# A change to a kernel

A Trainium2 kernel in raw Bass. Each change is traced through the code before it is run; then its result is given, and at the end why.

## The inputs

From the reference program:

~~~python
D_MODEL = 1024
BATCH = 1
SEQ = 512
DEPTH = 1
DEC_BATCH = 8
DEC_SEQ = 16
PAST_LEN = 256
CHUNK = 64
Q_BLOCK = 128
MLSTM_WIDTH = D_MODEL // 2
DIFF_WIDTH = D_MODEL - MLSTM_WIDTH
MLSTM_V_DIM = 128
MLSTM_QK_DIM = MLSTM_V_DIM // 2
N_MLSTM_HEADS = MLSTM_WIDTH // MLSTM_V_DIM
DIFF_V_DIM = 128
DIFF_QK_DIM = DIFF_V_DIM // 2
N_DIFF_HEADS = DIFF_WIDTH // DIFF_V_DIM
ROPE_DIM = DIFF_QK_DIM // 4
ROPE_THETA = 500000.0
D_FF = 2816
N_ADA = 9
NORM_EPS = 1e-6
PROJ_SIZES = (N_MLSTM_HEADS * MLSTM_QK_DIM, N_MLSTM_HEADS * MLSTM_QK_DIM, N_MLSTM_HEADS * MLSTM_V_DIM,
              MLSTM_WIDTH, N_MLSTM_HEADS, N_MLSTM_HEADS,
              N_DIFF_HEADS * 2 * DIFF_QK_DIM, N_DIFF_HEADS * 2 * DIFF_QK_DIM, N_DIFF_HEADS * DIFF_V_DIM)
kernel_name = 'hybrid_mlstm_diffattn_streaming_step'
_drawn_inputs = setup_inputs
def setup_inputs(seed: int = 0) -> dict:
    key = jax.random.key(seed)
    ks = jax.random.split(key, 24)
    f32 = jnp.float32
    def nrm(k, shape, s):
        return jax.random.normal(k, shape, f32) * s
    return {
        'x_prompt': nrm(ks[0], (BATCH, SEQ, D_MODEL), 1.0),
        'x_sample': nrm(ks[1], (DEC_BATCH, DEC_SEQ, D_MODEL), 1.0),
        'cache_k': nrm(ks[2], (DEPTH, DEC_BATCH, PAST_LEN, N_DIFF_HEADS, 2 * DIFF_QK_DIM), 1.0),
        'cache_v': nrm(ks[3], (DEPTH, DEC_BATCH, PAST_LEN, N_DIFF_HEADS, DIFF_V_DIM), 1.0),
        'state_C': nrm(ks[4], (DEPTH, DEC_BATCH, N_MLSTM_HEADS, MLSTM_V_DIM, MLSTM_QK_DIM), 0.3),
        'state_n': nrm(ks[5], (DEPTH, DEC_BATCH, N_MLSTM_HEADS, MLSTM_QK_DIM), 1.0),
        'state_m': nrm(ks[6], (DEPTH, DEC_BATCH, N_MLSTM_HEADS), 0.5),
        'c_prompt': nrm(ks[7], (BATCH, D_MODEL), 1.0),
        'c_sample': nrm(ks[8], (DEC_BATCH, D_MODEL), 1.0),
        'w_ada': nrm(ks[9], (DEPTH, D_MODEL, N_ADA * D_MODEL), D_MODEL ** -0.5),
        'b_ada': nrm(ks[10], (DEPTH, N_ADA * D_MODEL), 0.01),
        'g_norm': 1.0 + nrm(ks[11], (DEPTH, 6, D_MODEL), 0.05),
        'w_ffn1_in': nrm(ks[12], (DEPTH, D_MODEL, 2 * D_FF), D_MODEL ** -0.5),
        'w_ffn1_out': nrm(ks[13], (DEPTH, D_FF, D_MODEL), D_FF ** -0.5),
        'w_in': nrm(ks[14], (DEPTH, D_MODEL, PROJ_WIDTH), D_MODEL ** -0.5),
        'b_igate': nrm(ks[15], (DEPTH, N_MLSTM_HEADS), 0.1),
        'b_fgate': jnp.linspace(3.0, 6.0, N_MLSTM_HEADS, dtype=f32)[None, :] + nrm(ks[16], (DEPTH, N_MLSTM_HEADS), 0.1),
        'g_mlstm': 1.0 + nrm(ks[17], (DEPTH, N_MLSTM_HEADS, MLSTM_V_DIM), 0.05),
        'g_diff': 1.0 + nrm(ks[18], (DEPTH, N_DIFF_HEADS, DIFF_V_DIM), 0.05),
        'lambda_qk': nrm(ks[19], (DEPTH, 4, DIFF_QK_DIM), 0.1),
        'w_out': nrm(ks[20], (DEPTH, D_MODEL, D_MODEL), D_MODEL ** -0.5),
        'w_ffn2_in': nrm(ks[21], (DEPTH, D_MODEL, 2 * D_FF), D_MODEL ** -0.5),
        'w_ffn2_out': nrm(ks[22], (DEPTH, D_FF, D_MODEL), D_FF ** -0.5),
    }
def setup_inputs(seed=0):
    import zlib
    import numpy as np
    out = dict(_drawn_inputs(seed))
    spreads = {}
    factors = {'b_igate': 8.0, 'g_mlstm': 4.234, 'g_diff': 2.87}
    for name, (base, spread) in spreads.items():
        noise = np.random.default_rng([zlib.crc32(name.encode()), seed]).standard_normal(out[name].shape)
        drawn = base * np.exp(spread * noise) if base else spread * noise
        out[name] = __import__('jax').numpy.asarray(drawn.astype(out[name].dtype))
    for name, factor in factors.items():
        out[name] = (out[name] * factor).astype(out[name].dtype)
    return out
~~~

## The kernel

This version passes the check below. Parts that the changes do not touch are left out, as marked.

~~~python
from contextlib import ExitStack
import concourse.bass as bass
from concourse import mybir
P = 128
D = 1024
KT = D // P
SEQ, DB, DS, PAST = 512, 8, 16, 256
TOK = SEQ + DB * DS
NT = TOK // P
NTP = SEQ // P
HALF = TOK // 2
DFF = 2816
FT = DFF // P
NADA = 9
NB = 1 + DB
HM = HD = 4
DQ, DV = 64, 128
# ... lines 18 to 21 left out
UNIT = 2048
ADA_COLS = UNIT // KT
ADA_UNITS = NADA * D // ADA_COLS
ADA_FIRST = 2 * D // ADA_COLS // 2
ADA_OUT = ADA_UNITS - 2 * ADA_FIRST - FT
OUT_TURNS = FT // 2
# ... lines 28 to 30 left out
_c = 0
def _col(n):
# ... lines 33 to 41 stand in the diff
    c = np.zeros((P, CW), np.float32)
    i = np.arange(P)
    c[:, CI:CI + P] = np.eye(P)
# ... lines 45 to 67 left out
def chain(eng, done):
    count = [0]
# ... lines 70 to 84 left out
KB = 1024
def build(nc, i, o):
    with ExitStack() as ctx:
        base = (nc.sbuf_base + 31) // 32 * 32
        def at(name, off, shape, dt=F32):
            return nc.alloc_sbuf_tensor_at(name, shape, dt, offset=base + off)
        def sem(name):
            return ctx.enter_context(nc.semaphore(name))
        X = at("resid", 0, [P, NT, D])
        HTH = at("h_t_hi", 20 * KB, [P, KT, TOK], F32R)
# ... lines 95 to 100 stand in the diff
        CON = at("const", FIX, [P, CW])
        off = FIX + CW * 4
# ... lines 103 to 117 left out
        SCA = fixed("scale_t", [P, KT, NB])
# ... lines 119 to 121 left out
        AROW = fixed("mod_rows", [P, 2, ADA_COLS])
        SS = fixed("sum_squares", [P, 3, NT])
        RS = fixed("rstd", [P, 2, NT])
# ... lines 125 to 145 left out
        XN = at("x_norm", 138 * KB, [P, NT, D])
# ... lines 147 to 166 left out
        DVT = at("dv", M0, [P, NT, 512]); M0 += 10 * KB
# ... lines 168 to 199 left out
        A0 = 20 * KB
# ... lines 201 to 211 stand in the diff
        OB = at("out_b", B0, [P, DB, DV]); B0 += 4 * KB
        PS_ = at("probs_s", B0, [P, 2, PAST + DS]); B0 += 2 * KB + 128
# ... lines 214 to 224 left out
        PS = ctx.enter_context(nc.psum_tensor("ps", [P, 8, 512], F32))
        ident = CON[:, CI:CI + P]
        small_landed = sem("small_landed")
# ... lines 228 to 231 left out
        e_landed = [sem(f"e_landed{s}") for s in range(2)]
        e_mm = sem("e_mm")
        e_row = sem("e_row")
        e_tr = sem("e_tr")
        e_mod = sem("e_mod")
# ... lines 237 to 241 left out
        f_landed = [sem(f"f_landed{s}") for s in range(2)]
# ... lines 243 to 245 left out
        w_lo = sem("w_parts_lo")
        u_lo = sem("w_up_odd_lo")
# ... lines 248 to 253 left out
        l_landed = [sem(f"l_landed{s}") for s in range(2)]
# ... lines 255 to 258 left out
        y_copied = sem("y_copied")
# ... lines 260 to 263 left out
        y_sq = sem("y_sq")
        y_ms = sem("y_ms")
        y_rstd = sem("y_rstd")
        x_new = sem("x_new")
        x_sq = sem("x_sq")
        x_ms = sem("x_ms")
        x_rstd = sem("x_rstd")
        x_norm = sem("x_norm")
        x_tr = sem("x_tr")
        sca_ready = sem("sca_ready")
        v_p = sem("v_p")
        v_s = sem("v_s")
# ... lines 276 to 279 left out
        g_landed = [sem(f"g_landed{s}") for s in range(2)]
        g_hi = [sem(f"g_hi{s}") for s in range(2)]
        g_lo = [sem(f"g_lo{s}") for s in range(2)]
# ... lines 283 to 285 left out
        g_bank = sem("g_bank")
# ... lines 287 to 298 left out
        gb_landed = sem("gb_landed")
# ... lines 300 to 318 left out
        m_hn = sem("m_hn")
# ... lines 320 to 334 left out
        p_tr = sem("p_tr")
        p_t = sem("p_t")
        p_o = sem("p_o")
        p_copied = sem("p_copied")
        kc_landed = [sem(f"kc_landed{s}") for s in range(3)]
        vc_landed = [sem(f"vc_landed{s}") for s in range(3)]
# ... lines 341 to 344 left out
        s_ktr = sem("s_ktr")
# ... lines 346 to 351 left out
        s_o = sem("s_o")
# ... lines 353 to 367 left out
        ffn_in = [i[n].rearrange("l (k p) n -> p (l k) n", p=P) for n in ("w_ffn1_in", "w_ffn2_in")]
        ffn_out = [i[n].rearrange("l f n -> (l f) n") for n in ("w_ffn1_out", "w_ffn2_out")]
        w_in = i["w_in"].rearrange("l (k p) n -> p (l k) n", p=P)
        w_o = i["w_out"].rearrange("l (k p) n -> p (l k) n", p=P)
# ... lines 372 to 374 left out
        k_cache = i["cache_k"].rearrange("l b (k p) h d -> p (l b) k (h d)", p=P)
        v_cache = i["cache_v"].rearrange("l b (k p) h d -> p (l b) k (h d)", p=P)
        def unit_view(flat):
            return flat.rearrange("p (k n) -> p k n", k=KT)
# ... lines 379 to 385 stand in the diff
        def w_source(j, q):
# ... lines 387 to 396 stand in the diff
        PRODUCTS = [(0, 0, 0), (3, 5, 1), (4, 4, 2), (1, 1, 3), (5, 3, 4), (2, 6, 6), (6, 2, 7)]
# ... lines 398 to 407 left out
        def out_view(T, s, q=0):
            return T[:, q, s * 1024:(s + 1) * 1024]
        LATE = (OUT_TURNS + 1) // 2
        def out_act(T, s, group, q=0):
            return T[:, s, 0:2 * P] if q else T[:, s, OUT_COLS[group]]
        def act_tile(T, s, t, q=0):
            at0 = (t - OUT_TILES[1][0] if q else t) * P
            return T[:, s, at0:at0 + P]
        def out_landed(s, t, f, group):
# ... lines 417 to 423 stand in the diff
        def out_bank(t, half):
            return (0, 1, 2, 3, 4, 6, 5, 7, 0, 1)[2 * t + half]
# ... lines 426 to 438 stand in the diff
        def sample_transposed(k):
            return PS[:, 7, :].rearrange("p (b h q) -> p h b q", h=HD, q=DS) if k else PS[:, 7, :].rearrange("p (j t) -> p j t", j=4)
# ... lines 441 to 447 stand in the diff
            sp.dma_start(BG[0:6 * KT, 1, :], i["g_norm"].rearrange("l g (k p) -> (l g k) p", p=P)).then_inc(small_landed, 16)
            sp.dma_start(X[:, 0:NTP, :], x_p).then_inc(x_landed, 16)
            sp.dma_start(X[:, NTP, :], x_s).then_inc(x_landed, 16)
            def ada_load(n):
# ... lines 452 to 464 stand in the diff
                    ffn_in_load(0, r + 2, 0)
                    sp.wait_ge(u_lo, r + 2)
                    ffn_in_load(0, r + 2, 1)
                    ada_load(r + 2)
                sp.wait_ge(w_s4, REG)
                sp.wait_ge(u_lo, FT)
            def ffn_in_loads_second():
# ... lines 472 to 476 left out
                for m in range(4, FT):
                    used = REG + m - 4
# ... lines 479 to 496 left out
            def ffn_out_loads(f):
                for half in range(2):
# ... lines 499 to 510 left out
                    else:
                        for t in range(OUT_TURNS):
# ... lines 513 to 515 left out
                            for s in range(2):
                                if t != 1:
                                    used = n - 1 if t == 0 else n - 2
# ... lines 519 to 521 left out
                    if half == 0:
                        sp.wait_ge(f_act, (f + 1) * FT)
                        if f:
                            sp.wait_ge(x_spilled, 16 * NT)
                        for t in range(ADA_OUT, OUT_TURNS):
                            turn(t)
                            tile = t - ADA_OUT
                            if tile < NT:
                                back = x_spill[:, tile, :] if f else x_p[:, tile, :] if tile < NTP else x_s
# ... lines 531 to 536 stand in the diff
                sp.wait_ge(g_bank, 7 * NT)
# ... lines 538 to 549 left out
            with nc.allow_non_contiguous_dma(reason="a few numbers"):
                sp.dma_start(WSR[:, 0:DB], i["state_m"].rearrange("l b h -> (l h) b")).then_inc(gb_landed, 16)
                sp.dma_start(WSR[:, 8:9], i["b_igate"].rearrange("l h -> h l")).then_inc(gb_landed, 16)
                sp.dma_start(WSR[:, 9:10], i["b_fgate"].rearrange("l h -> h l")).then_inc(gb_landed, 16)
            sp.wait_ge(a_mm, FT + ADA_OUT)
            for s in range(2):
                sp.wait_ge(k_hi[s], 4 * OUT_TURNS)
                sp.wait_ge(k_lo[s], 4 * OUT_TURNS)
            for g, (name, c0, n) in enumerate(GROUPS):
                if g == 1:
# ... lines 560 to 565 stand in the diff
                    sp.wait_ge(g_lo[s], g)
                    v = grp_view(RAW, s, n)
                    if g == 0:
                        sp.dma_start(v[:, :, 0:256], w[:, 4 * s:4 * s + 4, 0:256]).then_inc(g_landed[s], 16)
                        with nc.allow_non_contiguous_dma(reason="the gates' few columns"):
# ... lines 571 to 595 stand in the diff
            sp.wait_ge(g_lo[1], len(GROUPS))
            for s in range(2):
                ffn_in_load(1, 1, s, 1)
            for t in range(NT):
                sp.wait_ge(x_new, NT + t + 1)
                sp.dma_start(x_spill[:, t, :], X[:, t, :]).then_inc(x_spilled, 16)
# ... lines 602 to 609 left out
        def _(act):
# ... lines 611 to 615 left out
            def norm_rows(p):
                for t in range(NT):
                    if p == 0:
                        act.wait_ge(x_landed, 32)
                    else:
                        act.wait_ge(x_new, (p - 1) * NT + t + 1)
                    act.activation(XN[:, t, :], X[:, t, :], ACT.Square, accum_out=SS[:, 0, t:t + 1]).then_inc(x_sq, 1)
                act.wait_ge(x_ms, rows_roots(p, 0))
                act.activation(RS[:, 0, :], SS[:, 0, :], ACT.Sqrt).then_inc(x_rstd, 1)
                act.wait_ge(x_rstd, rows_roots(p, 0))
                for t in range(NT - 2, NT):
                    act.activation(XN[:, t, :], X[:, t, :], ACT.Copy, scale=RS[:, 0, t:t + 1]).then_inc(x_norm, 1)
# ... lines 628 to 700 left out
            def ffn_turn(f, r, ada, ahead=None):
                first = isinstance(r, int) and r == f * REG
                if not first:
                    silu(1, r - 1, 7)
                    act.wait_ge(f_up, 7 * r - 4)
                weight_hi(6, f, r)
                act.wait_ge(f_p, 7 * r + 4 * (f + 1) + 1)
                act.activation(P1S[:, :], PS[:, 0, 0:HALF], ACT.Copy).then_inc(f_cp, 1)
                if ahead:
                    weight_hi(0, f, r + 1, ahead)
                silu(0, r, 3)
                if ahead:
                    weight_hi(1, f, r + 1, ahead)
                if ada:
                    ada_row(r + 2)
                if ahead:
                    for j in (5, 3, 4, 2):
                        weight_hi(j, f, r + 1, ahead)
            def ffn_in(f, ada):
# ... lines 720 to 732 left out
                if ada:
                    ada_row(1)
                weight_hi(2, f, f * REG, place(f, 2))
# ... lines 736 to 742 stand in the diff
                            ffn_turn(1, n * 2 + (REG - 1 + q), ada, (q, n + 1))
                ffn_turn(f, (f + 1) * REG - 1, ada)
# ... lines 745 to 747 left out
            def out_hi(s, t, f, group):
# ... lines 749 to 752 left out
                act.activation(out_view(WH, s, q), out_view(RAW, s, q), ACT.Copy).then_inc(k_hi[s], 1)
                cols = OUT_COLS[group]
                act.activation(out_act(ASTH, s, group, q), ACTT[:, bass.ds(2 * t + s, 1), cols].rearrange("p a n -> p (a n)"), ACT.Copy).then_inc(k_hi[s], 1)
            def roots_table():
                act.activation(WARM[:, :], CON[:, CONE:CONE + 1], ACT.Sqrt)
            def gate_evac(r, js):
# ... lines 759 to 767 stand in the diff
                for half in range(2):
                    if t in (2, 4) and half:
                        act.wait_ge(k_mm[1], OUT_TURNS * (2 * f + group + 1))
                    else:
                        act.wait_ge(out_done, 8 * f + 2 * t + half + 1 - group)
                    act.activation(Y[:, t, half * 512:(half + 1) * 512], PS[:, out_bank(t, half), :], ACT.Square,
                                   accum_out=SS[:, 1 + half, t:t + 1]).then_inc(y_sq, 1)
# ... lines 775 to 785 stand in the diff
                    if isinstance(t, int) and t == 0:
# ... lines 787 to 990 left out
            for k in range(KT):
                if k == 2:
                    act.wait_ge(hd_ms, 2)
                    act.activation(HRB[:, :], HRB[:, :], ACT.Sqrt, scale=(1.0 - LAM_INIT) ** 2).then_inc(hd_rstd, 1)
                act.wait_ge(hh_tr, k + 1)
                if k % 4 == 0:
                    act.activation(sample_heads(HTH, k), sample_transposed(k), ACT.Copy)
                act.activation(HTH[:, k, 0:SEQ], PS[:, 5 + k % 2, :], ACT.Copy).then_inc(hh_hi, 1)
# ... lines 999 to 1013 stand in the diff
            ffn_out(1)
        @block.tensor
        def _(pe):
            def mm(out, lhsT, rhs, start=True, stop=True):
                return pe.matmul(out, lhsT, rhs, start=start, stop=stop)
            pe.wait_ge(small_landed, 16 * 5)
# ... lines 1020 to 1027 left out
            def ada_strips(dst, w):
                for k in range(KT):
                    q = mm(dst(slice(32 * (k % 4), 32 * (k % 4) + 32)), CT[:, k, :], w[:, k, :], k < 4, k >= 4)
                return q
# ... lines 1032 to 1041 left out
            def norm(p, product):
                pe.wait_ge(x_norm, NT * (p + 1))
                for k in range(KT + 3):
                    if k < KT:
                        if k >= 2:
                            pe.wait_ge(v_p, KT * p + k - 1)
                            pe.wait_ge(v_s, KT * p + k - 1)
                        for t in range(NT):
                            dst = PS[:, 4 + k % 2, t * P:(t + 1) * P] if t < NTP else PS[:, 6 + k % 2, 0:P]
                            q = pe.transpose(dst, XN[:, t, k * P:(k + 1) * P], ident)
                        q.then_inc(x_tr, 1)
# ... lines 1053 to 1085 stand in the diff
                        q = mm(PS[:, 2 * s + a, 0:HALF], wt[:, PLAIN[m][2 * s + k % 2], k // 2, :], token_block(hi, k, a),
                               k == 0 and first, k == KT - 1 and last)
                return q
            def ffn_first(p):
                f = p // 2
                def product(k):
                    pe.wait_ge(h_hi, h_before(p) + k + 1)
                    pe.wait_ge(h_lo, h_before(p) + k + 1)
                    if k == 0:
                        pe.wait_ge(w_lo, 6 * REG * f + 6 * f + 3)
                    elif k == 1:
                        pe.wait_ge(u_lo, FT * f + 1)
                    for s in range(2):
                        q = plain_block(s, k, 0)
                        if k == KT - 1:
                            q.then_inc(f_p, 1)
# ... lines 1102 to 1114 left out
            def product(j, f, r, first=False):
                w, h, bank = PRODUCTS[j]
                if w == 2:
                    pe.wait_ge(u_lo, r + 2 * (f + 1) + 1)
                else:
                    pe.wait_ge(w_lo, 6 * r + 6 * (f + 1) + LO_ORDER.index(w) + 1)
                for kt in range(4):
                    if first and h >= 3:
                        pe.wait_ge(h_lo, h_before(2 * f) + KT + kt + 1)
                    for wt, ht, start in ((WHF, HH, True), (WHF, HL, False), (WLF, HH, False)):
                        q = mm(PS[:, bank, 0:HALF], wt[:, w, kt, :], ht[kt][:, h, :], kt == 0 and start, kt == 3 and wt is WLF)
                q.then_inc(f_p, 1)
            def ffn_turn(f, r, ada):
                first = isinstance(r, int) and r == f * REG
                if first:
                    pe.wait_ge(f_silu, 2 * r + 2 * (f + 1))
                else:
                    pe.wait_ge(f_cp, r)
                product(0, f, r)
                if first and ada:
                    ada_tr(1)
                if not first:
                    pe.wait_ge(f_up, 7 * r - 5)
                product(1, f, r, first)
                if first:
                    pe.wait_ge(f_act, r + 2 * (f + 1))
                product(2, f, r, first)
                if ada:
                    ada_mm(r + 2)
                for j, read in ((3, 4), (4, 2), (5, 1), (6, 0)):
                    if not first:
                        pe.wait_ge(f_up, 7 * r - read)
                    product(j, f, r, first and j < 6)
                if ada:
                    ada_tr(r + 2)
# ... lines 1150 to 1265 left out
            def project(g, s, t):
                n = GROUPS[g][2]
                if t == 0:
                    pe.wait_ge(g_hi[s], g + 1)
                    pe.wait_ge(g_lo[s], g + 1)
                if s == 0 and 1 <= g <= 7:
                    pe.wait_ge(g_free, NT * (g - 1) + t + 1)
                wh, wl = grp_view(WH, s, n), grp_view(WL, s, n)
                for k in range(4):
                    th, tl = (T[:, 4 * s + k, t * P:(t + 1) * P] for T in (HTH, HTL))
                    mm(PS[:, t, 0:n], th, wh[:, k, :], s == 0 and k == 0, False)
                    mm(PS[:, t, 0:n], th, wl[:, k, :], False, False)
                    q = mm(PS[:, t, 0:n], tl, wh[:, k, :], False, s == 1 and k == 3)
                return q
# ... lines 1280 to 1489 left out
            pe.wait_ge(p_exp, 2 * last_n)
# ... lines 1491 to 1503 stand in the diff
                pe.wait_ge(s_ktd, b + 1)
# ... lines 1505 to 1511 left out
            def s_combine(b):
# ... lines 1513 to 1515 left out
                for k in range(3):
                    n = P if k < 2 else DS
                    q = mm(PS[0:n, 4, k * P:(k + 1) * P], PS_[:, b % 2, k * P:k * P + n], MR[:, :])
# ... lines 1519 to 1532 stand in the diff
            for b in range(DB + 2):
# ... lines 1534 to 1559 left out
            for k in range(KT + 2):
# ... lines 1561 to 1568 left out
                if k < KT:
# ... lines 1570 to 1576 left out
                    for t in range(NTP):
                        q = pe.transpose(PS[:, 5 + k % 2, t * P:(t + 1) * P], src[:, t, (k % 4) * P:(k % 4 + 1) * P], ident)
                    q.then_inc(hh_tr, 1)
                if k == KT + 1:
# ... lines 1581 to 1594 stand in the diff
            ffn_in(1, False)
            ffn_out(1)
        @block.vector
        def _(dve):
            link = chain(dve, dvec)
            dve.memset(CT[:, :, NB:32], 0.0).then_inc(c_ready, 1)
# ... lines 1601 to 1606 left out
            def inverse_mean(col, tiles, squares, count, done):
                dve.wait_ge(squares, count)
                if col:
                    link(dve.tensor_tensor(SS[:, 1, tiles], SS[:, 1, tiles], SS[:, 2, tiles], ALU.add))
                link(dve.tensor_scalar(SS[:, col, tiles], SS[:, col, tiles], 1.0 / D, EPS, ALU.mult, ALU.add))
                dve.reciprocal(SS[:, col, tiles], SS[:, col, tiles]).then_inc(done, 1)
            def norm_rows(p):
                inverse_mean(0, slice(0, NT), x_sq, NT * (p + 1), x_ms)
                dve.wait_ge(x_rstd, rows_roots(p, 0))
                for t in range(NT - 2):
                    dve.tensor_scalar(XN[:, t, :], X[:, t, :], RS[:, 0, t:t + 1], None, ALU.mult).then_inc(x_norm, 1)
# ... lines 1618 to 1727 left out
            def ffn_in(f, ada):
# ... lines 1729 to 1752 left out
            def out_lo(s, t, n, group):
                q = t % 2 if group else 0
                dve.wait_ge(k_hi[s], 2 * n + 1)
                split_lo(out_view(WL, s, q), out_view(RAW, s, q), out_view(WH, s, q)).then_inc(k_lo[s], 1)
                dve.wait_ge(k_hi[s], 2 * n + 2)
# ... lines 1758 to 1765 stand in the diff
                    cols = slice(half * 512, (half + 1) * 512)
                    dve.tensor_tensor(Y[:, t, cols], PS[:, t, :], GATE_BUF[r][2][:, t // NTP, cols], ALU.mult).then_inc(y_copied, 1)
# ... lines 1768 to 1770 left out
            def tile_gated(r, t):
                if t == 0:
                    dve.wait_ge(gate_rows, 4 * (r + 1))
                for half in range(2):
                    dve.wait_ge(y_sq, y_count(r, t, half))
                    cols = slice(half * 512, (half + 1) * 512)
                    dve.tensor_tensor(Y[:, t, cols], PS[:, out_bank(t, half), :], GATE_BUF[r][2][:, t // NTP, cols], ALU.mult).then_inc(y_copied, 1)
            def add_tile(r, t):
                dve.wait_ge(y_copied, y_count(r, t, 1))
# ... lines 1780 to 1787 stand in the diff
                def turn(t, ada=False):
# ... lines 1789 to 1822 left out
                dve.wait_ge(y_rstd, roots(r, 1))
                for t in (3, 4):
                    add_tile(r, t)
# ... lines 1826 to 1836 stand in the diff
                        plain_lo(j, 0, 0)
            norm(0, first_weights)
            ffn_in(0, True)
            dve.wait_ge(a_mod, FT - 1)
            gate(0)
            ffn_out(0)
            dve.wait_ge(a_mod, FT + ADA_OUT)
# ... lines 1844 to 1869 left out
            bmask = CON[:, CBM:CBM + DB]
            def per_head(a, t):
# ... lines 1872 to 1878 stand in the diff
                dve.tensor_scalar(ROWB[:, SEQ:TOK], PS[0:HM, 7, P:2 * P], WSR[:, 9:10], None, ALU.add).then_inc(gates_row, 1)
# ... lines 1880 to 2128 left out
            for k in range(KT):
# ... lines 2130 to 2137 left out
                dve.wait_ge(hh_hi, k + 1)
                if k % 4 == 0:
# ... lines 2140 to 2152 stand in the diff
            gate(2)
            ffn_out(1)
        @block.gpsimd
        def _(pool):
# ... lines 2157 to 2164 left out
            def weight_sums(f, r, at0):
                a11, a12, a21, a22 = blocks(at0[0])
                for s in range(2):
                    pool.wait_ge(*raw_landed(s, f, at0))
                pool.wait_ge(w_lo, r * 6 + 6 * (f + 1))
                pool.tensor_tensor(WS1[:, :, :], a21, a22, ALU.add).then_inc(w_sums, 1)
                pool.tensor_tensor(WS3[:, :, :], a11, a21, ALU.subtract).then_inc(w_sums, 1)
                pool.wait_ge(w_sums, r * 3 + 1)
                pool.tensor_tensor(WS2[:, :, :], WS1[:, :, :], a11, ALU.subtract).then_inc(w_sums, 1)
                pool.wait_ge(w_sums, r * 3 + 3)
                if f == 0:
                    pool.wait_ge(w_lo, r * 6 + 8)
                pool.tensor_tensor(WS4[:, :, :], a12, WS2[:, :, :], ALU.subtract).then_inc(w_s4, 1)
            def token_sums(f, n):
                p, done = 2 * f, 4 * (4 * f + n)
# ... lines 2180 to 2187 left out
                pool.wait_ge(t_sums, done + 1)
                pool.tensor_tensor(t2, b22, t1, ALU.subtract).then_inc(t_sums, 1)
                pool.wait_ge(t_sums, done + 3)
                pool.tensor_tensor(t4, b21, t2, ALU.subtract).then_inc(t_sums, 1)
            def ffn_in(f):
                for n in range(4):
# ... lines 2194 to 2200 stand in the diff
                            weight_sums(1, n * 2 + (REG + q), (q, n + 1))
            pool.wait_ge(e_mm, 3)
# ... lines 2203 to 2209 stand in the diff
            link(q)
# ... lines 2211 to 2274 left out
def kernel(**inputs):
# ... lines 2276 to 2280 left out
    for name in _INS:
        a = np.ascontiguousarray(inputs[name])
        arrays[f"in_{name}"] = a
        ins[name] = nc.dram_tensor(f"in_{name}", a.shape, mybir.dt.from_np(a.dtype), kind="ExternalInput").ap()
    arrays["in_const"] = constants()
    ins["const"] = nc.dram_tensor("in_const", (P, CW), F32, kind="ExternalInput").ap()
# ... lines 2287 to 2291 left out
~~~

## The check

Each version is built for the chip and then run in the instruction-level simulator with its race detector on. The run must end, and the outputs must be finite and agree with the reference within bounds. A version can fail by a data race, a semaphore race, a deadlock, NaN or inf, wrong values, a read of memory that it has not written, or a refusal by the build. The simulator fills memory that was never written with NaN and refuses most reads of bytes that still belong to an earlier tile.

## Change 1, to the kernel above

~~~diff
--- before.py
+++ after.py
@@ -33,9 +33,11 @@
     global _c
     _c += n
     return _c - n
-CI, CMP, CMS, CBM = _col(P), _col(P), _col(P), _col(DB)
-CSEL, CS18, CROPE = _col(P), _col(NB), _col(NT * 24)
-CHEAD, CPAIR, CONE, CDELTA, CSIGN = _col(HM * P), _col(2 * P), _col(P), _col(HM * DB), _col(2)
+CI, CS18, CONE = _col(P), _col(NB), _col(P)
+CFIRST = _c
+CMP, CMS, CBM = _col(P), _col(P), _col(DB)
+CSEL, CROPE = _col(P), _col(NT * 24)
+CHEAD, CPAIR, CDELTA, CSIGN = _col(HM * P), _col(2 * P), _col(HM * DB), _col(2)
 CW = _c
 def constants():
     import numpy as np
@@ -95,6 +97,7 @@
         HTL = at("h_t_lo", 40 * KB, [P, KT, TOK], F32R)
         RAW = at("w_raw", 60 * KB, [P, 2, UNIT])
         RAW_START = [at(f"w_raw_start{u}", kb * KB, [P, UNIT]) for u, kb in enumerate((108, 116, 38, 46, 68, 184, 0, 8))]
+        RAW_SECOND = [at(f"w_raw_second{s}", kb * KB, [P, UNIT // 2]) for s, kb in enumerate((153, 188))]
         WH = at("w_hi", 76 * KB, [P, 2, UNIT], F32R)
         WL = at("w_lo", 92 * KB, [P, 2, UNIT], F32R)
         FIX = 193 * KB
@@ -201,11 +204,13 @@
         PR = at("probs", A0, [P, 2, 2, 512]); A0 += 8 * KB
         PTT = at("probs_t", A0, [P, 2, 512]); A0 += 4 * KB
         C3 = 108 * KB + 264 * NT * 4 + 10 * KB
-        KC = [at("k_cache0", A0, [P, 2, 512]), at("k_cache1", A0 + 4 * KB, [P, 2, 512]), at("k_cache2", C3, [P, 2, 512])]; A0 += 8 * KB
-        VC = [at("v_cache0", A0, [P, 2, 512]), at("v_cache1", A0 + 4 * KB, [P, 2, 512]), at("v_cache2", C3 + 4 * KB, [P, 2, 512])]; A0 += 8 * KB
+        KC = [at("k_cache0", A0, [P, 2, 512]), at("k_cache1", A0 + 4 * KB, [P, 2, 512]), at("k_cache2", C3, [P, 2, 512]),
+              at("k_cache3", 60 * KB, [P, 2, 512])]; A0 += 8 * KB
+        VC = [at("v_cache0", A0, [P, 2, 512]), at("v_cache1", A0 + 4 * KB, [P, 2, 512]), at("v_cache2", C3 + 4 * KB, [P, 2, 512]),
+              at("v_cache3", 64 * KB, [P, 2, 512])]; A0 += 8 * KB
         KCT = [at("k_cache_t0", A0, [P, HD, PAST]), at("k_cache_t1", 20 * KB, [P, HD, PAST])]; A0 += 4 * KB
         QBD = at("q_blocks", A0, [P, DB, HD, 32]); A0 += 4 * KB
-        VN = [at("v_new0", A0, [DS, 512]), at("v_new1", A0 + 2 * KB, [DS, 512]), at("v_new2", 28 * KB, [DS, 512])]; A0 += 4 * KB
+        VN = [at("v_new0", A0, [DS, 512]), at("v_new1", A0 + 2 * KB, [DS, 512]), at("v_new2", 110 * KB, [DS, 512]), at("v_new3", 68 * KB, [DS, 512])]; A0 += 4 * KB
         assert A0 <= 60 * KB
         B0 = 108 * KB
         GH = at("g_diff_rows", B0, [P, 512]); B0 += 4 * KB
@@ -379,7 +384,8 @@
         def ffn_view(T, s, q=0):
             return T[:, q, s * 1024:(s + 1) * 1024].rearrange("p (k n) -> p k n", k=KT)
         def raw_part(s, i, q=0):
-            return RAW[:, q, s * 1024:(s + 1) * 1024].rearrange("p (k i n) -> p i k n", i=2, n=P)[:, i, :, :]
+            T = RAW_SECOND[s][:, :] if q == 2 else RAW[:, q, s * 1024:(s + 1) * 1024]
+            return T.rearrange("p (k i n) -> p i k n", i=2, n=P)[:, i, :, :]
         REG = FT - 2
         def blocks(q):
             return [raw_part(s, i, q) for s in range(2) for i in range(2)]
@@ -387,10 +393,12 @@
             a11, a12, _, a22 = blocks(q)
             return (a11, a12, a22, WS3[:, :, :], WS2[:, :, :], WS1[:, :, :], WS4[:, :, :])[j]
         def place(f, m):
-            return (m % 2, m // 2) if f else (0, m)
+            if f:
+                return m % 2, m // 2
+            return (2, 0) if m == 1 else (0, max(m - 1, 0))
         def raw_landed(s, f, at0):
             q, n = at0
-            return (l_landed if q else f_landed)[s], 16 * (n + ((OUT_TURNS - LATE) if q else f * FT) + 1)
+            return (l_landed if q else f_landed)[s], 16 * (n + (0, OUT_TURNS - LATE + 1, 0)[q] + (f * (FT - 1) if q == 0 else 0) + 1)
         W_SLOT = (1, 4, 6, 2, 3, 5, 7)
         ORDER = (0, 1, 5, 3, 4, 2, 6)
         LO_ORDER = (0, 1, 5, 3, 4, 6)
@@ -417,7 +425,7 @@
             if group == 0:
                 return k_landed[s], 16 * (t + ((OUT_TURNS + LATE) * f + 1))
             if t % 2:
-                return l_landed[s], 16 * ((OUT_TURNS - LATE + FT // 2) * f + t // 2 + 1)
+                return l_landed[s], 16 * ((OUT_TURNS - LATE + FT // 2) * f + t // 2 + 2)
             return k_landed[s], 16 * ((OUT_TURNS + LATE) * f + OUT_TURNS + t // 2 + 1)
         OUT_TILES = ((0, 1, 2), (3, 4))
         OUT_COLS = (slice(0, 3 * P), slice(3 * P, TOK))
@@ -426,13 +434,20 @@
         def y_count(r, t, half):
             return 2 * NT * r + (NT * half + t if r == 1 else 2 * t + half) + 1
         def roots(r, group):
-            return (2 * r if r < 2 else 3) + group + 1
+            return 2 * r + group + 1
         def gate_bank(r, j):
             return 5 + j % 3 if r == 1 else (5, 7)[j % 2]
         def rows_roots(p, group):
-            return (0, 1, 3)[p] + group + 1
+            return max(2 * p - 1, 0) + group + 1
         def grp_view(T, s, n):
             return T[:, s, 0:4 * n].rearrange("p (k n) -> p k n", k=4)
+        CACHE = (0, 1, 2, 3, 0, 1, 2, 0)
+        def cache_sems(b):
+            s = CACHE[b]
+            return (kc_landed[s], vc_landed[s]) if s < 3 else (e_landed[0], e_landed[1])
+        def cache_landed(b, values):
+            n = 16 * ADA_FIRST if CACHE[b] == 3 else 0
+            return cache_sems(b)[values], n + (32 if values else 16) * CACHE[:b + 1].count(CACHE[b])
         def sample_heads(T, k):
             cols = T[:, k:k + 4, SEQ:TOK]
             return cols.rearrange("p h (b q) -> p h b q", q=DS) if k else cols
@@ -441,7 +456,7 @@
         block = ctx.enter_context(nc.Block())
         @block.sync
         def _(sp):
-            sp.dma_start(CON[:, :], i["const"]).then_inc(small_landed, 16)
+            sp.dma_start(CON[:, 0:CFIRST], i["const"][:, 0:CFIRST]).then_inc(small_landed, 16)
             sp.dma_start(CALL[0:1, :], i["c_prompt"]).then_inc(small_landed, 16)
             sp.dma_start(CALL[1:NB, :], i["c_sample"]).then_inc(small_landed, 16)
             sp.dma_start(BG[0:NADA * KT, 0, :], i["b_ada"].rearrange("l (r p) -> (l r) p", p=P)).then_inc(small_landed, 16)
@@ -452,13 +467,16 @@
                 sp.wait_ge(a_mm, n)
                 sp.dma_start(unit_view(RAW[:, 1, :]), w_ada[:, :, bass.ds((2 * ADA_FIRST + n) * ADA_COLS, ADA_COLS)]).then_inc(a_landed, 16)
             def ffn_in_load(f, m, s, q=0):
-                sp.dma_start(ffn_view(RAW, s, q), ffn_in[f][:, :, bass.ds(m * P + s * DFF, P)]).then_inc((l_landed if q else f_landed)[s], 16)
+                to = RAW_SECOND[s][:, :].rearrange("p (k n) -> p k n", k=KT) if q == 2 else ffn_view(RAW, s, q)
+                sp.dma_start(to, ffn_in[f][:, :, bass.ds(m * P + s * DFF, P)]).then_inc((l_landed if q else f_landed)[s], 16)
             def ffn_in_loads_first():
+                for s in range(2):
+                    ffn_in_load(0, 1, s, 2)
+                sp.wait_ge(w_lo, 3)
+                sp.wait_ge(u_lo, 1)
+                for s in range(2):
+                    ffn_in_load(0, 2, s)
                 for m in (1, 2):
-                    sp.wait_ge(w_lo, 3 * m)
-                    sp.wait_ge(u_lo, m)
-                    for s in range(2):
-                        ffn_in_load(0, m, s)
                     ada_load(m)
                 with sp.Fori(1, REG) as r:
                     sp.wait_ge(w_s4, r)
@@ -531,6 +549,7 @@
                                 sp.dma_start(X[:, tile, :], back).then_inc(x_landed, 16)
             sp.wait_ge(e_mm, 3)
             ada_load(0)
+            sp.dma_start(CON[:, CFIRST:CW], i["const"][:, CFIRST:CW]).then_inc(gb_landed, 16)
             ffn_in_loads_first()
             ffn_out_loads(0)
             def mixer_loads():
@@ -560,6 +579,10 @@
                     sp.dma_start(GHM[:, :], i["g_mlstm"].rearrange("l h v -> l (h v)").to_broadcast([P, 512])).then_inc(gb_landed, 16)
                 elif g == 8:
                     mixer_loads()
+                    for s in range(2):
+                        sp.wait_ge(g_hi[s], g)
+                        sp.wait_ge(g_lo[s], g)
+                    continue
                 w = w_in if g < 7 else w_o
                 for s in range(2):
                     sp.wait_ge(g_hi[s], g)
@@ -571,25 +594,26 @@
                             sp.dma_start(v[:, :, 256:264], w[:, 4 * s:4 * s + 4, C_G:C_G + 8]).then_inc(g_landed[s], 16)
                     else:
                         sp.dma_start(v, w[:, 4 * s:4 * s + 4, c0:c0 + n]).then_inc(g_landed[s], 16)
+            def keys_load(b):
+                sp.dma_start(KC[CACHE[b]][:, :, :], k_cache[:, b, :, :]).then_inc(cache_sems(b)[0], 16)
+            def values_load(b):
+                sp.dma_start(VC[CACHE[b]][:, :, :], v_cache[:, b, :, :]).then_inc(cache_sems(b)[1], 16)
+                sp.dma_start(VN[CACHE[b]][:, :], DVT[b * DS:(b + 1) * DS, NTP, :]).then_inc(cache_sems(b)[1], 16)
             sp.wait_ge(st_out, 16 * 11)
-            def keys_load(b):
-                sp.dma_start(KC[b % 3][:, :, :], k_cache[:, b, :, :]).then_inc(kc_landed[b % 3], 16)
-            def values_load(b):
-                sp.dma_start(VC[b % 3][:, :, :], v_cache[:, b, :, :]).then_inc(vc_landed[b % 3], 16)
-                sp.dma_start(VN[b % 3][:, :], DVT[b * DS:(b + 1) * DS, NTP, :]).then_inc(vc_landed[b % 3], 16)
-            for b in range(3):
-                if b == 2:
-                    sp.wait_ge(p_tr, NTP * HD)
-                    sp.wait_ge(p_o, NTP * HD)
+            sp.wait_ge(m_hn, 2 * NT)
+            for b in range(4):
                 keys_load(b)
                 values_load(b)
-            for b in range(3, DB + 1):
-                if b < DB:
-                    sp.wait_ge(s_ktr, 2 * (b - 2))
-                    keys_load(b)
-                if 3 < b <= DB:
-                    sp.wait_ge(s_o, b - 3)
-                    values_load(b - 1)
+            for b in range(4, DB):
+                used = (0, 1, 2, 4)[b - 4]
+                sp.wait_ge(s_ktr, 2 * (used + 1))
+                keys_load(b)
+                sp.wait_ge(s_o, used + 1)
+                values_load(b)
+            sp.wait_ge(s_ktr, 2 * 4)
+            sp.wait_ge(s_o, 4)
+            for s in range(2):
+                sp.dma_start(grp_view(RAW, s, 512), w_o[:, 4 * s:4 * s + 4, 512:1024]).then_inc(g_landed[s], 16)
             sp.wait_ge(g_lo[0], len(GROUPS))
             for s in range(2):
                 ffn_in_load(1, 0, s)
@@ -736,7 +760,7 @@
                 ffn_turn(f, f * REG, ada, place(f, 3))
                 if f == 0:
                     with act.Fori(1, REG - 1) as r:
-                        ffn_turn(0, r, ada, (0, r + 3))
+                        ffn_turn(0, r, ada, (0, r + 2))
                 else:
                     with act.Fori(1, REG // 2) as n:
                         for q in range(2):
@@ -759,9 +783,9 @@
                 for j in js:
                     act.wait_ge(gate_mm, 4 * r + j + 1)
                     act.activation(GATE_BUF[r][2][:, j // 2, 512 * (j % 2):512 * (j % 2) + 512], PS[:, gate_bank(r, j), :], ACT.Copy).then_inc(gate_rows, 1)
-            def y_squares(r, half, done):
-                for t in range(NT):
-                    act.wait_ge(*done(t))
+            def half_squares(half, tiles):
+                for t in tiles:
+                    act.wait_ge(g_bank, NT * (7 + half) + t + 1)
                     act.activation(Y[:, t, half * 512:(half + 1) * 512], PS[:, t, :], ACT.Square, accum_out=SS[:, 1 + half, t:t + 1]).then_inc(y_sq, 1)
             def tile_squares(f, t):
                 group = t // 3
@@ -775,11 +799,11 @@
             def y_root(r, group, tiles):
                 act.wait_ge(y_ms, roots(r, group))
                 act.activation(RS[:, 1, tiles], SS[:, 1, tiles], ACT.Sqrt).then_inc(y_rstd, 1)
-            def row_squares(t):
-                act.wait_ge(x_new, t + 1)
+            def row_squares(t, p=1):
+                act.wait_ge(x_new, NT * (p - 1) + t + 1)
                 act.activation(XN[:, t, :], X[:, t, :], ACT.Square, accum_out=SS[:, 0, t:t + 1]).then_inc(x_sq, 1)
-            def row_root(group, tiles):
-                act.wait_ge(x_ms, rows_roots(1, group))
+            def row_root(group, tiles, p=1):
+                act.wait_ge(x_ms, rows_roots(p, group))
                 act.activation(RS[:, 0, tiles], SS[:, 0, tiles], ACT.Sqrt).then_inc(x_rstd, 1)
             def ffn_out(f):
                 def turn(t, ada=False):
@@ -999,15 +1023,28 @@
             act.wait_ge(g_half, 8)
             grp_hi(8, 0)
             gate_evac(1, range(4))
-            y_squares(1, 0, lambda t: (g_bank, NT * 7 + t + 1))
+            half_squares(0, range(3))
+            act.wait_ge(g_bank, NT * 8)
             grp_hi(8, 1)
+            half_squares(0, range(3, NT))
+            roots_table()
+            half_squares(1, range(3))
+            y_root(1, 0, slice(0, 3))
             act.wait_ge(g_half, 9)
             for j in (0, 1):
                 plain_hi(j, 1, 0)
-            roots_table()
-            y_squares(1, 1, lambda t: (g_bank, NT * 8 + t + 1))
-            y_root(1, 0, slice(0, NT))
-            norm_rows(2)
+            row_squares(0, 2)
+            row_squares(1, 2)
+            half_squares(1, range(3, 4))
+            row_squares(2, 2)
+            half_squares(1, range(4, NT))
+            row_root(0, slice(0, 3), 2)
+            y_root(1, 1, slice(3, NT))
+            for t in (3, 4):
+                row_squares(t, 2)
+            row_root(1, slice(3, NT), 2)
+            act.wait_ge(x_rstd, rows_roots(2, 1))
+            act.activation(XN[:, 4, :], X[:, 4, :], ACT.Copy, scale=RS[:, 0, 4:5]).then_inc(x_norm, 1)
             act.wait_ge(g_bank, NT * 9)
             norm(2, lambda k: plain_hi(2 + k, 1, 0) if k < 2 else None)
             ffn_in(1, False)
@@ -1053,33 +1090,38 @@
                     if k >= 3:
                         product(k - 3)
             def first_norm(product):
-                for n in range(ADA_FIRST + 1):
-                    if n < ADA_FIRST:
-                        pe.wait_ge(e_mod, 2 * n)
-                        for s in range(2):
-                            pe.wait_ge(e_landed[s], 16 * (n + 1))
-                            q = ada_strips(lambda strip: PS[strip, 7, s * ADA_COLS:(s + 1) * ADA_COLS], unit_view(RAW_START[2 * n + s][:, :]))
-                        q.then_inc(e_mm, 1)
-                    if n:
-                        product(2 * n - 2)
-                    if n < ADA_FIRST:
-                        pe.wait_ge(e_row, n + 1)
-                        for s in range(2):
-                            for j in range(2):
-                                q = mm(PS[:, 7, (2 * s + j) * NB:(2 * s + j + 1) * NB], AROW[:, s, j * P:(j + 1) * P], CON[:, CS18:CS18 + NB])
-                        q.then_inc(e_tr, 1)
-                        if n == 0:
-                            pe.wait_ge(x_norm, NT)
-                        pe.wait_ge(v_p, 2 * n)
-                        pe.wait_ge(v_s, 2 * n)
-                        for k in (2 * n, 2 * n + 1):
-                            pe.transpose(PS[:, 6, (k % 2) * P:(k % 2 + 1) * P], XN[:, NTP, k * P:(k + 1) * P], ident)
-                        for k in (2 * n, 2 * n + 1):
-                            for t in range(NTP):
-                                q = pe.transpose(PS[:, 4 + k % 2, t * P:(t + 1) * P], XN[:, t, k * P:(k + 1) * P], ident)
-                            q.then_inc(x_tr, 1)
-                    if n:
-                        product(2 * n - 1)
+                def strips(n):
+                    pe.wait_ge(e_mod, 2 * n)
+                    for s in range(2):
+                        pe.wait_ge(e_landed[s], 16 * (n + 1))
+                        q = ada_strips(lambda strip: PS[strip, 7, s * ADA_COLS:(s + 1) * ADA_COLS], unit_view(RAW_START[2 * n + s][:, :]))
+                    q.then_inc(e_mm, 1)
+                def columns(n):
+                    pe.wait_ge(e_row, n + 1)
+                    for s in range(2):
+                        for j in range(2):
+                            q = mm(PS[:, 7, (2 * s + j) * NB:(2 * s + j + 1) * NB], AROW[:, s, j * P:(j + 1) * P], CON[:, CS18:CS18 + NB])
+                    q.then_inc(e_tr, 1)
+                    if n == 0:
+                        pe.wait_ge(x_norm, NT)
+                    pe.wait_ge(v_p, 2 * n)
+                    pe.wait_ge(v_s, 2 * n)
+                    for k in (2 * n, 2 * n + 1):
+                        pe.transpose(PS[:, 6, (k % 2) * P:(k % 2 + 1) * P], XN[:, NTP, k * P:(k + 1) * P], ident)
+                    for k in (2 * n, 2 * n + 1):
+                        for t in range(NTP):
+                            q = pe.transpose(PS[:, 4 + k % 2, t * P:(t + 1) * P], XN[:, t, k * P:(k + 1) * P], ident)
+                        q.then_inc(x_tr, 1)
+                for n in range(2):
+                    strips(n)
+                    columns(n)
+                for n in range(2, ADA_FIRST):
+                    product(2 * n - 4)
+                    strips(n)
+                    product(2 * n - 3)
+                    columns(n)
+                for k in range(KT - 4, KT):
+                    product(k)
             def plain_block(s, k, m):
                 for wt, hi, first, last in ((WHF, True, True, False), (WHF, False, False, False), (WLF, True, False, True)):
                     for a in range(2):
@@ -1491,13 +1533,13 @@
             pe.wait_ge(p_copied, NTP)
             pe.wait_ge(qbd_ready, 1)
             def s_key_transposes(b):
-                pe.wait_ge(kc_landed[b % 3], 16 * (b // 3 + 1))
+                pe.wait_ge(*cache_landed(b, 0))
                 if b >= 2:
                     pe.wait_ge(s_kta, b - 1)
                     pe.wait_ge(s_ktd, b - 1)
                 for k in range(2):
                     for h in range(HD):
-                        q = pe.transpose(PS[:, 6 * (b % 2) + k, h * P:(h + 1) * P], KC[b % 3][:, k, h * P:(h + 1) * P], ident)
+                        q = pe.transpose(PS[:, 6 * (b % 2) + k, h * P:(h + 1) * P], KC[CACHE[b]][:, k, h * P:(h + 1) * P], ident)
                     q.then_inc(s_ktr, 1)
             def s_score(b):
                 pe.wait_ge(s_kta, b + 1)
@@ -1519,14 +1561,14 @@
                 q.then_inc(s_ptr, 1)
             def s_out(b):
                 pe.wait_ge(s_pt, 2 * (b + 1))
-                pe.wait_ge(vc_landed[b % 3], 32 * (b // 3 + 1))
+                pe.wait_ge(*cache_landed(b, 1))
                 if b:
                     pe.wait_ge(s_ob, b)
                 for k in range(3):
                     for h in range(HD):
                         rows, cols = slice(32 * h, 32 * h + 32), slice(h * DV, (h + 1) * DV)
                         probs = PTS[:, k, rows] if k < 2 else PTS[0:DS, k, rows]
-                        values = VC[b % 3][:, k, cols] if k < 2 else VN[b % 3][:, cols]
+                        values = VC[CACHE[b]][:, k, cols] if k < 2 else VN[CACHE[b]][:, cols]
                         q = mm(PS[rows, 5, 0:DV], probs, values, k == 0, k == 2)
                 q.then_inc(s_o, 1)
             s_key_transposes(0)
@@ -1581,14 +1623,13 @@
                     gate_mms(1, range(3))
                 if k >= 2:
                     output_block(k - 2)
-            for s in range(2):
-                for t in range(NT):
-                    if s == 0:
-                        pe.wait_ge(y_copied, 2 * NT + t + 1)
-                    q = project(8, s, t)
-                    if s == 1:
-                        q.then_inc(g_bank, 1)
+            for s, t in ((0, 0), (0, 1), (1, 0), (0, 2), (1, 1), (0, 3), (1, 2), (0, 4), (1, 3), (1, 4)):
                 if s == 0:
+                    pe.wait_ge(y_copied, 2 * NT + t + 1)
+                q = project(8, s, t)
+                if s == 1:
+                    q.then_inc(g_bank, 1)
+                elif t == NT - 1:
                     q.then_inc(g_half, 1)
             pe.wait_ge(y_copied, 4 * NT)
             norm(2, ffn_first(2))
@@ -1758,8 +1799,8 @@
                 cols = OUT_COLS[group]
                 split_lo(out_act(ASTL, s, group, q), ACTT[:, bass.ds(2 * t + s, 1), cols].rearrange("p a n -> p (a n)"),
                          out_act(ASTH, s, group, q)).then_inc(k_lo[s], 1)
-            def y_gated(r, half):
-                for t in range(NT):
+            def y_gated(r, half, tiles):
+                for t in tiles:
                     dve.wait_ge(y_sq, y_count(r, t, half))
                     if t == 0 and half == 0:
                         dve.wait_ge(gate_rows, 4 * (r + 1))
@@ -1780,8 +1821,8 @@
                 if r != 1:
                     dve.wait_ge(x_landed, 32 + 16 * NT * (r // 2) + 16 * (t + 1))
                 dve.scalar_tensor_tensor(X[:, t, :], Y[:, t, :], RS[:, 1, t:t + 1], X[:, t, :], ALU.mult, ALU.add).then_inc(x_new, 1)
-            def norm_row(t, group):
-                dve.wait_ge(x_rstd, rows_roots(1, group))
+            def norm_row(t, group, p=1):
+                dve.wait_ge(x_rstd, rows_roots(p, group))
                 dve.tensor_scalar(XN[:, t, :], X[:, t, :], RS[:, 0, t:t + 1], None, ALU.mult).then_inc(x_norm, 1)
             def ffn_out(f):
                 n0 = 2 * f * OUT_TURNS
@@ -1826,11 +1867,6 @@
                 if f == 0:
                     inverse_mean(0, slice(3, 5), x_sq, 2 * NT, x_ms)
                     norm_row(3, 1)
-            def residual(r):
-                inverse_mean(1, slice(0, NT), y_sq, 2 * NT * (r + 1), y_ms)
-                dve.wait_ge(y_rstd, roots(r, 0))
-                for t in range(NT):
-                    add_tile(r, t)
             def first_weights(k):
                 if k == 1:
                     for j in range(4):
@@ -1872,7 +1908,7 @@
                 return COLE[:, a, t, :].rearrange("p (h d) -> p h d", d=1).to_broadcast([P, HM, DQ])
             def gate_rows_in():
                 dve.wait_ge(gates_tr, 1)
-                dve.wait_ge(gb_landed, 16 * 4)
+                dve.wait_ge(gb_landed, 16 * 5)
                 dve.tensor_scalar(ROWA[:, 0:SEQ], PS[0:HM, 5, :], WSR[:, 8:9], None, ALU.add).then_inc(gates_row, 1)
                 dve.tensor_scalar(ROWA[:, SEQ:TOK], PS[0:HM, 7, 0:P], WSR[:, 8:9], None, ALU.add).then_inc(gates_row, 1)
                 dve.tensor_scalar(ROWB[:, 0:SEQ], PS[0:HM, 6, :], WSR[:, 9:10], None, ALU.add).then_inc(gates_row, 1)
@@ -2140,13 +2176,28 @@
                     dve.tensor_tensor(sample_heads(HTL, k), sample_transposed(k), sample_heads(HTH, k).bitcast(F32), ALU.subtract)
                 dve.tensor_tensor(HTL[:, k, 0:SEQ], PS[:, 5 + k % 2, :], HTH[:, k, 0:SEQ].bitcast(F32), ALU.subtract).then_inc(hh_lo, 1)
             grp_lo(8, 0)
-            y_gated(1, 0)
+            y_gated(1, 0, range(3))
             grp_lo(8, 1)
+            y_gated(1, 0, range(3, NT))
+            y_gated(1, 1, range(3))
+            inverse_mean(1, slice(0, 3), y_sq, y_count(1, 2, 1), y_ms)
+            dve.wait_ge(y_rstd, roots(1, 0))
+            for t in range(3):
+                add_tile(1, t)
             for j in (0, 1):
                 plain_lo(j, 1, 0)
-            y_gated(1, 1)
-            residual(1)
-            norm_rows(2)
+            y_gated(1, 1, range(3, 4))
+            inverse_mean(0, slice(0, 3), x_sq, 2 * NT + 3, x_ms)
+            y_gated(1, 1, range(4, NT))
+            inverse_mean(1, slice(3, NT), y_sq, y_count(1, 4, 1), y_ms)
+            dve.wait_ge(y_rstd, roots(1, 1))
+            for t in (3, 4):
+                add_tile(1, t)
+            for t in range(2):
+                norm_row(t, 0, 2)
+            inverse_mean(0, slice(3, NT), x_sq, 3 * NT, x_ms)
+            norm_row(2, 0, 2)
+            norm_row(3, 1, 2)
             norm(2, lambda k: plain_lo(1 + k, 1, 0) if k in (1, 2) else None)
             ffn_in(1, False)
             dve.wait_ge(gate_bc, 4)
@@ -2194,7 +2245,7 @@
                     token_sums(f, n)
                 if f == 0:
                     with pool.Fori(0, REG) as r:
-                        weight_sums(0, r, (0, r + 2))
+                        weight_sums(0, r, (0, r + 1))
                 else:
                     with pool.Fori(0, REG // 2) as n:
                         for q in range(2):
@@ -2203,7 +2254,7 @@
             ffn_in(0)
             gate_broadcast(0)
             link = chain(pool, poold)
-            pool.wait_ge(gb_landed, 16 * 4)
+            pool.wait_ge(gb_landed, 16 * 5)
             for t in range(NT):
                 pool.wait_ge(g_free, 3 * NT + t + 1)
                 q = pool.tensor_tensor(OG[:, t, :], OG[:, t, :], GHM[:, :], ALU.mult)
~~~

### Trace

1. Hunks in order.
 - Constants: columns regrouped so that CI, CS18 and CONE come before CFIRST; the rest follow.
 - RAW_SECOND: two new [P, 1024] fp32 buffers at 153 KB and 188 KB.
 - Caches: KC, VC and VN gain a fourth slot (60, 64, 68 KB); VN[2] moves to 110 KB.
 - `raw_part`, `place`, `raw_landed`, `out_landed`: q == 2 selects RAW_SECOND; landed counts shift.
 - `roots`: new counts; `rows_roots`: rewritten, same counts. CACHE, `cache_sems` and `cache_landed` are new; slot 3 uses e_landed.
 - SP: CON is loaded in two DMAs, the second on gb_landed; feed-forward unit 1 goes to RAW_SECOND early; the w_out second half is loaded after the caches; new cache schedule.
 - ACT: `place` shift, half squares, row squares with p.
 - PE: `first_norm` split into strips and columns; cache slots; interleaved project(8).
 - DVE: residual 1 split into tiles 0-2 and 3-4; gb_landed wait raised from 64 to 80.
 - Pool: at0 is r + 1; gb_landed wait 80.

2. CON split. `sp.dma_start(CON[:, CFIRST:CW], ...)` adds 16 to gb_landed. Printed increments: this one, three WSR loads and GHM, five in all, 80. The waits `16 * 5` on DVE and Pool match that full count. The early readers printed are ident (CI), CS18 in `columns`, and CONE in `roots_table`, all in the first part, under small_landed. Other early readers of the second part would stand in left-out lines. This closes as far as printed.

3. RAW_SECOND space. `UNIT // 2` is 1024 fp32, so 4 KB. Slot 1 spans 188 to 192 KB, below FIX at 193 KB, and overlaps RAW_START[5] (184 to 192 KB). Slot 0 spans 153 to 157 KB. The printed neighbour there is `XN = at("x_norm", 138 * KB, [P, NT, D])`: NT = 640 / 128 = 5 and D = 1024, so 5 × 4 KB = 20 KB, from 138 to 158 KB. Both use the same `base`, so slot 0 lies inside XN. Per tile: tile 3 spans 150 to 154 KB, and columns 768 to 1023 (k = 6, 7) sit at 153 to 154 KB. Tile 4 spans 154 to 158 KB, and columns 0 to 767 (k = 0 to 5) sit at 154 to 157 KB.

4. Question: when is slot 0 written? The SP lines are `sp.wait_ge(e_mm, 3)`, `ada_load(0)` (which waits only `a_mm` >= 0), the CON DMA, then `ffn_in_loads_first()`, whose first statements are `ffn_in_load(0, 1, s, 2)` for s = 0, 1. The old `sp.wait_ge(w_lo, 3)` and `sp.wait_ge(u_lo, 1)` now follow these loads. The only non-trivial order before the write is therefore e_mm >= 3.

5. Question: does e_mm >= 3 cover every read of XN? ADA_FIRST = 2048 / 256 / 2 = 4, so `strips` runs for n = 0 to 3, and each adds 1 to e_mm on its last matmul. PE order by hand:
 - strips(0), columns(0): e_mm 1, transposes k = 0, 1.
 - strips(1), columns(1): e_mm 2, transposes k = 2, 3.
 - n = 2: product(0), strips(2): e_mm 3; product(1); columns(2): transposes k = 4, 5.
 - n = 3: product(2), strips(3): e_mm 4; product(3); columns(3): transposes k = 6, 7.
 After the third increment the PE still runs columns(2) and columns(3). `pe.transpose(PS[:, 6, ...], XN[:, NTP, k * P:(k + 1) * P], ident)` with NTP = 4 and k = 4, 5 reads 156 to 157 KB. `XN[:, t, k * P:(k + 1) * P]` with t = 3 and k = 6, 7 reads 153 to 154 KB. Both lie in slot 0.

6. Question: does anything else order those reads before the load? The reads signal x_tr. No SP line between the e_mm wait and the load waits on x_tr, or on h_hi, w_lo or u_lo, which could follow it. A wait placed earlier in SP's stream for all eight transposes would make the e_mm wait pointless; none is printed. In the other direction, PE does not wait for f_landed or l_landed before columns(2) and (3). RAW_SECOND[0] is loaded with s = 0 on f_landed or l_landed, `(l_landed if q else f_landed)[s]` giving l_landed, whose value 16 is waited for only by the readers of weight unit 1. DMA and PE use separate SBUF ports and, as the Trainium skill's overview says, engines are ordered only by semaphores. The DMA write and the PE reads are unordered. A schedule in which the data lands first also transposes weights in place of normalised rows.

7. Slot 1 under the same test. RAW_START[5] is 2 * n + s with n = 2, s = 1, read by strips(2), whose last matmul is the third e_mm. The Trainium skill states that matmuls complete in program order, so e_mm >= 3 covers that buffer. RAW[:, 1, :] at 68 KB overlaps RAW_START[4], also n = 2, and closes the same way. The wait fits 188 KB and not 153 KB.

8. Counts for the moved unit. `raw_landed` for q = 2 gives 16 * (1 + 0 + 1) = 32 with n = 1 passed, but `place(0, 1)` returns (2, 0), so n = 0 and the value is 16, the first l_landed increment. `out_landed` for odd t shifts by one, to t // 2 + 2, which accounts for that load. For q = 0, m = 2 gives n = 1 and waits 32, the second f_landed load after m = 0. `f * (FT - 1)` drops the missing load. These agree. Pool's `(0, r + 1)` and ACT's `(0, r + 2)` both fall by one with it.

9. Caches. CACHE = (0, 1, 2, 3, 0, 1, 2, 0): for b = 4 to 7 the previous users are 0, 1, 2, 4, matching `used`. s_ktr >= 2 * (used + 1) and s_o >= used + 1 guard each reload. Slot 3 counts from 16 * 4 = 64 on e_landed, so keys wait 80 and values 96. KC[3], VC[3] and VN[3] lie in RAW (60 to 76 KB); SP first waits g_hi and g_lo at 8 for both s. The w_out load waits s_ktr 8 and s_o 4, which covers b = 3. This closes.

10. Residual 1. `roots(2, 0)` is 5 and `rows_roots(2, 0)` is 4: with the split, y_ms gains two per round and x_ms runs 1, 2, 2. This is consistent. For project(8), each (1, t) follows (0, t) in the listed order, so accumulation in bank t is right; g_half comes at (0, 4).

11. Forecast. One fault is certain from the printed lines: the DMA into RAW_SECOND[0] at 153 KB is ordered only after e_mm 3, while PE transposes of XN tile 3 (k = 6, 7) and tile 4 (k = 4, 5) come later and are unordered with it. It arises in the first norm, before the caches and residual 1. Wrong values may follow, but the race detector should report the access first: a data race.

Verdict before the run: it fails with a data race (chance of passing: 4 in 100).

### Result

The version failed with a data race.

~~~text
RaceCondition: Single-core race (core 0)
WRITE(w_raw_second0_61) without proper synchronization with prior op READ(x_norm_110) which is PE instruction #115, but this WRITE is only synchronized with PE instructions through #98. The current op is SDMA packets on HWDGE queue of SP (qSPDynamicHW) engines 0,1,2,3,4,5,6,7,8,9,10,11,12,13,14,15 (#19 on engine 0).
Prior Instruction I-2544 :  PE Matmult wait:S[v_s]>=4 out=[dt.float32@ps_set+3072:[[4096, 128], [1, 128]]] in=[dt.float32@const_65_set:[[1579, 128], [1, 128]], dt.float32@x_norm_110_set+4608:[[5120, 128], [1, 128]]] start_tensor_calc=True stop_tensor_calc=True is_transpose=True tile_size=(128, 128) tile_position=(0, 0) 
Current Instruction I-224 :  SP DMACopy out=[dt.float32@w_raw_second0_61_set:[[1024, 128], [128, 8], [1, 128]]] in=[dt.float32@in_w_ffn1_in_set+128:[[5632, 128], [720896, 8], [1, 128]]] queue=qSPDynamicHW mode=Copy oob_is_err=True cce_op=AluOpType.bypass single_packet=False ant_dge_precooked=True  update:S[l_landed0]+=16
~~~

## Trying a fix

Steps 3 to 6 found it: `w_raw_second0` is written by SP (I-224) while PE reads `x_norm`+4608, tile 4, k = 4; PE is synchronized only through #98, under #115. The load needs `x_tr` >= KT; slot 1 keeps `e_mm` >= 3 and goes first.

~~~diff
--- before.py
+++ after.py
@@ -471,5 +471,7 @@
                 sp.dma_start(to, ffn_in[f][:, :, bass.ds(m * P + s * DFF, P)]).then_inc((l_landed if q else f_landed)[s], 16)
             def ffn_in_loads_first():
-                for s in range(2):
+                for s in (1, 0):
+                    if s == 0:
+                        sp.wait_ge(x_tr, KT)
                     ffn_in_load(0, 1, s, 2)
                 sp.wait_ge(w_lo, 3)
~~~

The eighth `x_tr` increment sits on the last transpose of `columns(3)`, after every read of XN in the first norm, and later increments follow it on PE. The printed products before it need only unit 0, loaded already. The new risk is a deadlock, if a left-out ACT line needs unit 1 before that increment. A second fault in the many later hunks, caches or residual 1, may also have been hidden. Chance of passing: 72 in 100.

The patched version passed the check.

The run confirms that `x_tr` >= KT closes the race and that no deadlock follows in the simulator; the patched version was not run on a chip. The order is needed. Its price: PE passes `w_lo` 3 and `u_lo` 1 before the eighth `x_tr`, so the load of slot 0 no longer runs ahead of those two waits, and SP's loads behind it come after the eighth `x_tr` too. "loaded already" rests on left-out lines. A free offset for slot 0 is the other place to mend.

## Why change 1 failed

The rule is that engines are ordered only by semaphores, and that unsynchronised access to the same memory is a real hazard; it comes from the overview in the Trainium skill and the race detector's message. A chip could transpose weights instead of normalised rows; not run. In the kernel before the change, unit 1 went to `RAW`, outside `XN`, after waits on `w_lo` and `u_lo`.

The trace in hindsight. Steps 3 to 6 decided it. Step 7's clearing of slot 1 is consistent with the patched version, which leaves 188 KB under `e_mm` >= 3. Step 2 rests on unseen readers of the later constants, and step 8 on the left-out load of unit 0; step 9 relies on four earlier e_landed loads that are not printed. The moved `VN[2]` was not examined. The patched version keeps all those lines, so the simulator raised no objection to them; that says nothing of a chip.

To carry over. When a load is hoisted ahead of its old waits into a buffer at a hand-chosen offset, list every tensor covering those bytes and check that the remaining wait comes after the last read or write of those bytes, not merely after the last read of a neighbouring slot's bytes.
